# A change to a kernel

A Trainium2 kernel in raw Bass. Each change is traced through the code before it is run; then its result is given, and at the end why.

## The inputs

From the reference program:

~~~python
D_MODEL = 1024
BATCH = 1
SEQ = 128
DEPTH = 2
DEC_BATCH = 1
DEC_SEQ = 1024
PAST_LEN = 128
GRID_W = 64
N_MIXERS = 2
N_MLA = (DEPTH + 1) // 2
N_SSM = DEPTH // 2
N_MOD = 6
EPS = 1e-6
MLA_HEADS = 8
QK_NOPE = 128
QK_ROPE = 64
V_HEAD = 128
Q_LORA = 384
KV_LORA = 256
ROPE_THETA = 10000.0
ROPE_PAIRS_PER_AXIS = QK_ROPE // 4
Q_BLOCK = 128
ATTN_SCALE = (QK_NOPE + QK_ROPE) ** -0.5
D_INNER = 2 * D_MODEL
SSM_HEAD_DIM = 64
SSM_HEADS = D_INNER // SSM_HEAD_DIM
SSM_GROUPS = 4
D_STATE = 128
D_CONV = 3
CHUNK = 128
CONV_DIM = D_INNER + 2 * SSM_GROUPS * D_STATE
IN_PROJ_DIM = D_INNER + CONV_DIM + 2 * SSM_HEADS
N_EXPERTS = 16
D_FF_EXPERT = 1024
CAPACITY_FACTOR = 2
kernel_name = 'hybrid_mla_ssd_ecmoe_diffusion_step'
~~~

The reference program's inputs, by name, type and shape:

~~~text
x_prompt: float32 [1, 128, 1024]
x_sample: float32 [1, 1024, 1024]
cache_ckv: float32 [1, 1, 128, 256]
cache_krope: float32 [1, 1, 128, 64]
state_ssm: float32 [1, 1, 2, 32, 64, 128]
c: float32 [1, 1024]
c_ctx: float32 [1024]
w_mod: float32 [2, 1024, 6144]
b_mod: float32 [2, 6144]
norm1_g: float32 [2, 1024]
norm2_g: float32 [2, 1024]
final_norm_g: float32 [1024]
mla_w_dq: float32 [1, 1024, 384]
mla_q_norm_g: float32 [1, 384]
mla_w_uq: float32 [1, 384, 1536]
mla_w_dkv: float32 [1, 1024, 320]
mla_kv_norm_g: float32 [1, 256]
mla_w_ukv: float32 [1, 256, 2048]
mla_w_o: float32 [1, 1024, 1024]
ssm_w_in: float32 [1, 1024, 5184]
ssm_conv_w: float32 [1, 3072, 3]
ssm_conv_b: float32 [1, 3072]
ssm_dt_bias: float32 [1, 2, 32]
ssm_a_log: float32 [1, 2, 32]
ssm_d_skip: float32 [1, 32]
ssm_norm_g: float32 [1, 2048]
ssm_w_out: float32 [1, 2048, 1024]
moe_w_router: float32 [2, 1024, 16]
moe_w_gate: float32 [2, 16, 1024, 1024]
moe_w_up: float32 [2, 16, 1024, 1024]
moe_w_down: float32 [2, 16, 1024, 1024]
~~~

## The kernel

This version passes the check below. Parts that the changes do not touch are left out, as marked.

~~~python
from contextlib import ExitStack
import numpy as np
import concourse.bass as bass
from concourse import mybir
F32 = mybir.dt.float32
F32R = mybir.dt.float32r
U32 = mybir.dt.uint32
ACT = mybir.ActivationFunctionType
ALU = mybir.AluOpType
X = mybir.AxisListType.X
P = 128
D = 1024
KD = D // P
SEQ, DEC = 128, 1024
T = SEQ + DEC
NB = T // P
TILE = 384
NT = T // TILE
DEPTH = 2
EPS = 1e-6
HEADS, NOPE, ROPE, VD = 8, 128, 64, 128
QR, KVR = 384, 256
KQ, KKV = QR // P, KVR // P
PAST = 128
KEYS = T + PAST
SAMPLE_KEYS = PAST + DEC
SCALE = (NOPE + ROPE) ** -0.5
GRID_W = 64
THETA = 10000.0
DI = 2048
HD = 64
SH = DI // HD
SG = 4
NS = 128
HPG = SH // SG
GN = SG * NS
CONV = DI + 2 * GN
MC = CONV // P
IN_DIM = DI + CONV + 2 * SH
NE = 16
FF = 1024
# ... lines 42 to 47 stand in the diff
    def __init__(self, eng, sem, turn=0, per_turn=0, before=0):
        self.eng, self.sem, self.base, self.n = eng, sem, turn * per_turn + before, 0
    def did(self, ins):
        ins.then_inc(self.sem, 1)
        self.n += 1
    def settle(self):
        self.eng.wait_ge(self.sem, self.base + self.n)
# ... lines 55 to 60 left out
def exact_products(pe, out, left, right, first=True, last=True):
    (lh, ll), (rh, rl) = left, right
    pe.matmul(out, lh, rh, start=first, stop=False)
# ... lines 64 to 72 left out
    def sb(self, name, shape, dt=F32):
        return self.ctx.enter_context(self.nc.sbuf_tensor(f"{self.name}_{name}", shape, dt))
    def sem(self, name):
        s = self.nc.alloc_semaphore(f"{self.name}_{name}")
        self.sems.append(s)
        return s
# ... lines 79 to 88 left out
class Modulation:
    R = 4
    ROWS, COLS = 7, 6
    def __init__(self, st, g, io, l, groups, ring=4, room=None):
# ... lines 93 to 96 left out
        self.row = st.sb("m_row", [P, 512])
# ... lines 98 to 107 left out
    def tensor(self, pe, at, k0=0, k1=KD):
        PS, g = self.g.PS, self.g
        for k in range(k0, k1):
            n = KD * at + k
            if k == 0 and at:
                pe.wait_ge(self.row_ok, at)
            pe.wait_ge(self.w_in[n % self.R], 16 * (n // self.R) + 16)
            for u in range(4):
                last = pe.matmul(PS[32 * u:32 * u + 32, self.ROWS, :], g.cond[:, k], self.w[n % self.R][:, u], start=(k == 0),
                                 stop=(k == KD - 1))
            last.then_inc(self.row_mm, 1)
    def turn(self, pe, at):
        PS, g = self.g.PS, self.g
        pe.wait_ge(self.row_ok, at + 1)
        if at:
            pe.wait_ge(self.col_ok, at)
        for m in range(4):
            last = pe.transpose(PS[:, self.COLS, P * m:P * m + P], self.row[:, P * m:P * m + P], g.ident[:])
        last.then_inc(self.col_mm, 1)
    def scalar(self, act, at):
        act.wait_ge(self.row_mm, KD * at + KD)
        if at:
            act.wait_ge(self.col_mm, at)
        act.copy(self.row[:], self.g.PS[:, self.ROWS, :]).then_inc(self.row_ok, 1)
    def vector(self, dve, at):
        PS, g, l = self.g.PS, self.g, self.l
        i = self.groups[at]
        dve.wait_ge(self.col_mm, at + 1)
        bias = g.bcol[:, 48 * l + 16 * i:48 * l + 16 * i + 16].rearrange("p (u m) -> p m u", u=4)
        dve.tensor_tensor(g.modc[:, l, 16 * i:16 * i + 16, :].rearrange("p (u m) c -> p m u c", u=4),
                          PS[:, self.COLS, :].rearrange("p (m u r) -> p m u r", u=4, r=32)[:, :, :, 0:2],
                          bias.unsqueeze(3).to_broadcast([P, 4, 4, 2]), ALU.add).then_inc(self.col_ok, 1)
        dve.wait_ge(self.col_ok, at + 1)
        w, at_g = ((0, V_N1), (1, V_N2))[i > 0]
        for b0, b1, j in ((0, 1, 0), (1, NB, 1)):
            nb = b1 - b0
            if i != 2:
                m0 = (0, 24)[i]
                dve.tensor_copy(g.shift[:, l, w, :, b0:b1],
                                g.modc[:, l, m0:m0 + 8, j:j + 1].to_broadcast([P, KD, nb])).then_inc(self.done, 1)
            if i != 1:
                m0 = (8, None, 32)[i]
                dve.scalar_tensor_tensor(
# ... lines 151 to 153 left out
                    op0=ALU.add, op1=ALU.mult).then_inc(self.done, 1)
def start(nc, g, io, hT, room):
    with Stage(nc, "start") as st:
# ... lines 157 to 168 left out
        turned, ev_a, ev_d = st.sem("turned"), st.sem("ev_a"), st.sem("ev_d")
        mod = Modulation(st, g, io, 0, [0, 1], room=room)
        PS = g.PS
        def out_cols(i, u):
            return bass.ds(i * 3 * P + u * P, P)
        with nc.Block(no_gpsimd_drain=True) as block:
            @block.sync
            def _(sp):
                mod.sync(sp)
            @block.scalar
            def _(act):
                act.dma_start(rows_a[:], io["b_mod"].rearrange("l (m p) -> (l m) p", p=P)).then_inc(small, 16)
                for at, name in ((V_N1, "norm1_g"), (V_N2, "norm2_g"), (V_C, "c"), (V_QG, "mla_q_norm_g"),
                                 (V_KVG, "mla_kv_norm_g"), (V_SG, "ssm_norm_g"), (V_CB, "ssm_conv_b")):
                    rows = io[name].rearrange("l (m p) -> (l m) p", p=P)
# ... lines 184 to 204 left out
                with act.Fori(0, 3) as i:
                    for u in range(3):
                        act.wait_ge(turned, 3 * i + u + 1)
# ... lines 208 to 213 left out
            def _(pool):
                pool.memset(g.ident[:], 0.0).then_inc(made, 1)
                pool.memset(g.ones[:], 1.0).then_inc(made, 1)
                pool.wait_ge(made, 2)
                pool.affine_select(out=g.ident[:], in_=g.ident[:], compare_op=ALU.not_equal, fill=1.0, base=0,
                                   pattern=[[-1, P]], channel_multiplier=1).then_inc(made, 1)
                pool.memset(g.fold[:], 0.0).then_inc(made, 1)
                for n, base in enumerate((0, 64, -64)):
                    pool.wait_ge(made, 4 + n)
                    pool.affine_select(out=g.fold[:], in_=g.fold[:], compare_op=ALU.not_equal, fill=1.0, base=base,
                                       pattern=[[-1, P]], channel_multiplier=1).then_inc(made, 1)
                pool.affine_select(out=g.upper[:], in_=g.ones[:], compare_op=ALU.is_ge, fill=0.0, base=0,
                                   pattern=[[1, P]], channel_multiplier=-1).then_inc(made, 1)
                pool.affine_select(out=g.lower[:], in_=g.ones[:], compare_op=ALU.is_ge, fill=0.0, base=0,
                                   pattern=[[-1, P]], channel_multiplier=1).then_inc(made, 1)
            @block.tensor
            def _(pe):
                pe.wait_ge(small, 16 * 10)
                pe.wait_ge(made, 3)
                pe.transpose(PS[:, 1, 0:V_ALL], rows_b[:], g.ident[0:V_ALL, 0:V_ALL]).then_inc(turned_s, 1)
                pe.transpose(PS[:, 0, 0:96], rows_a[:], g.ident[0:96, 0:96]).then_inc(turned_s, 1)
                for j in range(3):
                    pe.transpose(PS[:, 2 + j, 0:MC], rows_c[:, j:3 * P:3], g.ident[0:MC, 0:MC]).then_inc(turned_s, 1)
# ... lines 237 to 239 left out
                def turn_block(i, u):
# ... lines 241 to 245 left out
                    last.then_inc(turned, 1)
# ... lines 247 to 256 left out
            def _(dve):
# ... lines 258 to 265 left out
                dve.tensor_scalar(ssq[:], ssq[:], 1.0 / D, EPS, ALU.mult, ALU.add).then_inc(ms, 1)
# ... lines 267 to 269 left out
                def scale_block(i, u):
                    dve.wait_ge(turned, 3 * i)
                    dve.tensor_scalar(xn[:, u], x[:, bass.ds(3 * i + u, 1), :].squeeze(1),
                                      rstd[:, bass.ds(3 * i + u, 1)], None, ALU.mult).then_inc(xn_ok, 1)
                def evacuate(i, u):
                    dve.wait_ge(turned, 3 * i + u + 1)
                    for k in range(4):
                        dve.tensor_scalar(hT[:, k, out_cols(i, u)], PS[:, 2 * u, P * k:P * k + P],
                                          g.gain[:, 0, 0, k, bass.ds(3 * i + u, 1)],
                                          g.shift[:, 0, 0, k, bass.ds(3 * i + u, 1)],
                                          ALU.mult, ALU.add).then_inc(ev_d, 1)
# ... lines 281 to 292 left out
def norm(nc, g, io, layer, which, hT=None, q=None):
    with Stage(nc, f"norm{layer}{which}") as st:
# ... lines 295 to 306 left out
        turned = st.sem("turned")
        ev_a = st.sem("ev_a")
        ev_d = st.sem("ev_d")
        PS = g.PS
        router = which == 1
        mod = None if router else Modulation(st, g, io, layer, [2])
        split = isinstance(hT, tuple)
        if router or split:
            hs = st.sb("hs", [P, 3, KD, P])
        if split:
            hi_ok, lo_ok = st.sem("hi_ok"), st.sem("lo_ok")
        if router:
            wr = st.sb("wr", [P, KD, NE])
            mx = st.sb("mx", [P, NB])
# ... lines 321 to 327 stand in the diff
            less = st.sb("less", [P, NB, NE])
            less_ok = st.sem("less_ok")
            ex_ok = st.sem("ex_ok")
            chain = st.sem("chain")
            pr_ok = st.sem("pr_ok")
            pt = st.sem("pt")
            af = st.sem("af")
        def h_out(u, i, k0, k1):
            if router or split:
                return hs[:, u, k0:k1, :]
            return hT[:, k0:k1, bass.ds(i * 3 * P + u * P, P)]
        with nc.Block(no_gpsimd_drain=True) as block:
            @block.sync
            def _(sp):
# ... lines 342 to 349 left out
                if router:
# ... lines 351 to 358 left out
            def _(act):
# ... lines 360 to 367 left out
                with act.Fori(0, 3) as i:
                    for u in range(3):
                        act.wait_ge(turned, 3 * i + u + 1)
                        if router:
# ... lines 372 to 379 left out
                        if split:
                            act.wait_ge(ev_a, 12 * i + 4 * u + 4)
                            act.wait_ge(ev_d, 12 * i + 4 * u + 4)
                            act.copy(hT[0][:, :, bass.ds(i * 3 * P + u * P, P)], hs[:, u]).then_inc(hi_ok, 1)
                if mod:
                    mod.scalar(act, 0)
# ... lines 386 to 395 stand in the diff
                dve.reciprocal(rstd[:], root[:]).then_inc(rs, 1)
                dve.wait_ge(rs, 1)
                with dve.Fori(0, 3) as i:
                    for u in range(3):
                        dve.wait_ge(turned, 3 * i)
                        if router:
# ... lines 402 to 404 left out
                    for u in range(3):
                        dve.wait_ge(turned, 3 * i + u + 1)
                        if router:
# ... lines 408 to 410 left out
                        for k in range(4):
                            dve.tensor_scalar(h_out(u, i, k, k + 1).squeeze(1), PS[:, 2 * u, P * k:P * k + P],
                                              g.gain[:, layer, which, k, bass.ds(3 * i + u, 1)],
                                              g.shift[:, layer, which, k, bass.ds(3 * i + u, 1)],
                                              ALU.mult, ALU.add).then_inc(ev_d, 1)
                if mod:
                    mod.vector(dve, 0)
                if router:
                    steps = Steps(dve, chain)
                    logits = PS[:, 6, 0:NB * NE].rearrange("p (b e) -> p b e", e=NE)
                    dve.wait_ge(lg, 3)
                    steps.alone(dve.tensor_reduce(mx[:], logits, X, ALU.max))
                    dve.tensor_tensor(less[:], logits, mx[:].unsqueeze(2).to_broadcast([P, NB, NE]),
                                      ALU.subtract).then_inc(less_ok, 1)
# ... lines 425 to 436 stand in the diff
                    with pool.Fori(0, 3) as i:
                        for u in range(3):
                            cols = bass.ds(i * 3 * P + u * P, P)
                            pool.wait_ge(hi_ok, 3 * i + u + 1)
                            pool.tensor_tensor(hT[1][:, :, cols], hs[:, u], hT[0][:, :, cols].bitcast(F32),
                                               ALU.subtract).then_inc(lo_ok, 1)
            @block.tensor
            def _(pe):
                if router:
# ... lines 446 to 448 left out
                with pe.Fori(0, 3) as i:
                    for u in range(3):
# ... lines 451 to 453 left out
                        for k in range(KD):
                            last = pe.transpose(PS[:, 2 * u + k // 4, P * (k % 4):P * (k % 4) + P],
                                                xn[:, u, P * k:P * k + P], g.ident[:])
                        last.then_inc(turned, 1)
                    if router:
                        for u in range(3):
                            pe.wait_ge(ev_a, 12 * i + 4 * u + 4)
                            pe.wait_ge(ev_d, 12 * i + 4 * u + 4)
                            for k in range(KD):
                                last = pe.matmul(PS[:, 6, bass.ds(i * 3 * NE + NE * u, NE)], hs[:, u, k], wr[:, k],
                                                 start=(k == 0), stop=(k == KD - 1))
                        last.then_inc(lg, 1)
                if mod:
                    mod.tensor(pe, 0, 4, KD)
# ... lines 468 to 477 stand in the diff
        sqr = st.sb("sqr", [P, KQ + KKV, TILE])
        root = st.sb("root", [P, 2, TILE])
        rinv = st.sb("rinv", [P, 2, TILE])
        kc = st.sb("kc", [P, TILE])
# ... lines 482 to 489 left out
        prod, sq, sums, rt, rc = st.sem("prod"), st.sem("sq"), st.sem("sums"), st.sem("rt"), st.sem("rc")
        kc_ok, fold, k2_ok, lat_ok = st.sem("kc_ok"), st.sem("fold"), st.sem("k2_ok"), st.sem("lat_ok")
        tp, cache_ok, out_ok, stored = st.sem("tp"), st.sem("cache_ok"), st.sem("out_ok"), st.sem("stored")
        hi_ok, lo_ok = st.sem("hi_ok"), st.sem("lo_ok")
        mod = Modulation(st, g, io, 0, [2], room=m.wo_whole)
        PS = g.PS
# ... lines 496 to 498 left out
        def to_split(i):
            if i is None:
                c = slice(T, KEYS)
# ... lines 502 to 506 left out
        with nc.Block(no_gpsimd_drain=True) as block:
            @block.sync
            def _(sp):
# ... lines 510 to 515 left out
                at, h = QR + KVR + ROPE, ROPE // 2
                sp.dma_start(w[:, :, at:at + h], dkv[:, :, KVR + h:KVR + ROPE]).then_inc(w_in, 16)
                sp.dma_start(w[:, :, at + h:at + ROPE], dkv[:, :, KVR:KVR + h]).then_inc(w_in, 16)
# ... lines 519 to 527 left out
            def _(pe):
# ... lines 529 to 531 left out
                pe.transpose(PS[:, 0, P * KKV:P * KKV + P], ckr[:], g.ident[:]).then_inc(tp, 1)
# ... lines 533 to 565 left out
                pe.transpose(PS[:, 0, P * KKV:P * KKV + ROPE], k2[0:ROPE, 0:P], g.ident[0:ROPE, 0:ROPE]).then_inc(tp, 1)
                mod.turn(pe, 0)
            @block.scalar
            def _(act):
                def rounded(i):
                    for pair, c, values in to_split(i):
                        act.copy(part(pair[0], c), values).then_inc(hi_ok, 1)
# ... lines 573 to 595 left out
            def _(pool):
                def rest(i, before):
                    for n, (pair, c, values) in enumerate(to_split(i)):
                        pool.wait_ge(hi_ok, before + n + 1)
                        pool.tensor_tensor(part(pair[1], c), values, part(pair[0], c).bitcast(F32), ALU.subtract).then_inc(lo_ok, 1)
                rest(None, 0)
                with pool.Fori(0, NT) as i:
                    rest(i, 3 * i + 2)
# ... lines 604 to 633 left out
    for c0, c1, at in ((0, hw, 0), (hw, hw + 32, NOPE + 32), (hw + 32, hw + 64, NOPE)):
# ... lines 635 to 638 left out
def mla_heads(nc, g, io, m, early):
    with Stage(nc, "attn") as st:
# ... lines 641 to 664 left out
        t_mm, pt_hi, pt_lo = st.sem("t_mm"), st.sem("pt_hi"), st.sem("pt_lo")
        pv_mm, ot_ok = st.sem("pv_mm"), st.sem("ot_ok")
        PS = g.PS
# ... lines 668 to 671 left out
        def before(j):
# ... lines 673 to 690 left out
        with nc.Block(no_gpsimd_drain=True) as block:
            @block.sync
            def _(sp):
                early.load(sp)
                with sp.Fori(1, HEADS) as h:
                    sp.wait_ge(w_lo, 2 * h)
                    load_q(sp, io, m, h)
                    sp.wait_ge(v_mm, h)
                    load_kv(sp, io, m, h)
            @block.tensor
            def _(pe):
# ... lines 702 to 724 left out
                def values(h, j):
# ... lines 726 to 937 left out
    half, k0 = piece
    eng.dma_start(to, w_dram.rearrange("(k p) n -> p k n", p=P)[:, k0:k0 + 4, 512 * half:512 * half + 512]).then_inc(sem, 16)
def project_out(nc, g, io, name, layer, kd, ks, w_dram, take, early):
    with Stage(nc, name) as st:
        KG = 4
# ... lines 943 to 961 left out
        PS = g.PS
        with nc.Block(no_gpsimd_drain=True) as block:
            @block.sync
            def _(sp):
                def body(n, u, b, grp):
# ... lines 967 to 972 left out
                    rows = bass.ds(b * P, P) if grp else slice(0, P)
# ... lines 974 to 1017 left out
            def _(act):
                first = [p for p in late if p in to_split]
# ... lines 1020 to 1023 left out
                for n, (half, k0) in enumerate(to_split):
                    act.wait_ge(w_in[half, k0], 16)
                    act.copy(w_hi[:, k0:k0 + KG, 512 * half:512 * half + 512], w[half, k0]).then_inc(hi_ok, 1)
# ... lines 1027 to 1032 left out
            def rest(eng, n):
                half, k0 = to_split[n]
                rows, cs = slice(k0, k0 + KG), slice(512 * half, 512 * half + 512)
# ... lines 1036 to 1039 left out
            def _(dve):
                dve.sem_inc(gated, 1)
                for j in range(2):
                    dve.tensor_copy(t[:, j].rearrange("p (k n) -> p k n", k=KD),
                                    g.modc[:, layer, 16:24, j:j + 1].to_broadcast([P, KD, P])).then_inc(gr_in, 1)
# ... lines 1045 to 1054 left out
                def body(n, u, b, grp):
# ... lines 1056 to 1061 left out
                    rows = PS[:, 2 * u:2 * u + 2, :]
                    if factor is None:
                        dve.tensor_tensor(out, rows, gate, ALU.mult).then_inc(gated, 1)
                    else:
                        dve.scalar_tensor_tensor(out=out, in0=rows, scalar=factor, in1=gate, op0=ALU.mult,
                                                 op1=ALU.mult).then_inc(gated, 1)
                    dve.wait_ge(gated, n + 2)
                    dve.tensor_tensor(x[:, u], x[:, u], t[:, u], ALU.add).then_inc(added, 1)
                block_loop(dve, body)
            @block.gpsimd
            def _(pool):
                for n in range(0, len(to_split), turns_):
                    rest(pool, n)
                def body(n, u, b, grp):
                    pool.wait_ge(added, n + 1)
                    rows = bass.ds(b * P, P) if grp else slice(0, P)
                    pool.dma_start(g.res[rows, :], x[:, u]).then_inc(saved[u], 16)
                block_loop(pool, body)
def mla_out(nc, g, io, m, early):
    def take(st, mm):
# ... lines 1082 to 1084 left out
        def scalar(act, n, u, b, grp):
            act.wait_ge(mm, n)
            cols = bass.ds(b * P, P) if grp else slice(0, P)
            act.copy(oc[:, u], m.oT[:, :, cols])
            act.copy(oc_hi[:, u], m.oT[:, :, cols]).then_inc(oc_hi_ok, 1)
        def vector(dve, n, u):
            dve.wait_ge(oc_hi_ok, n + 1)
            dve.tensor_tensor(oc_lo[:, u], oc[:, u], oc_hi[:, u].bitcast(F32), ALU.subtract).then_inc(oc_ok, 1)
        return (oc_hi, oc_lo), oc_ok, {"scalar": scalar, "vector": vector}
    project_out(nc, g, io, "wo", 0, HEADS, HEADS, io["mla_w_o"][0], take, early)
def mixture(nc, g, io, layer):
    with Stage(nc, f"mix{layer}") as st:
# ... lines 1097 to 1103 left out
                view = w[layer].rearrange("e (k p) n -> p e k n", p=P)
                sp.dma_start(buf[:, half], view[:, bass.ds(e, 1), :, 512 * half:512 * half + 512].squeeze(1)
                             ).then_inc(s[half], 16)
        mw.load = load
        choose(nc, g, io, layer, mw)
# ... lines 1109 to 1120 stand in the diff
            @block.sync
            def _(sp):
                if mod:
# ... lines 1124 to 1175 stand in the diff
        wg, wu, wg_in, wu_in = mw.wg, mw.wu, mw.wg_in, mw.wu_in
        wd = st.sb("wd", [P, 2, KD, HB])
        wd_hi, wd_lo = st.sb("wd_hi", [P, 2, KD, HB], F32R), st.sb("wd_lo", [P, 2, KD, HB], F32R)
        x_s = st.sb("x_s", [P, D])
        x_p = st.sb("x_p", [P, P])
        id_s = st.sb("id_s", [P, 2], U32)
        id_p = st.sb("id_p", [P, 2], U32)
        xT = st.sb("xT", [P, KD, CAP])
        sg = st.sb("sg", [P, KD, CAP])
        hid_hi, hid_lo = st.sb("hid_hi", [P, KD, CAP_S], F32R), st.sb("hid_lo", [P, KD, CAP_S], F32R)
        hid_p = st.sb("hid_p", [P, KD, 2, CAP_P])
# ... lines 1187 to 1200 left out
        PS = g.PS
# ... lines 1202 to 1204 left out
        def turns(eng, body):
            with eng.Fori(0, NE - 1) as e:
                body(e, True)
            body(NE - 1, False)
        def trio(bank, a, b):
            return PS[:, bank, 0:(b - a) * CAP].rearrange("p (m c) -> p m c", c=CAP)
        with nc.Block(no_gpsimd_drain=True) as block:
            @block.sync
            def _(sp):
# ... lines 1214 to 1219 left out
                with sp.Fori(1, NE) as e:
# ... lines 1221 to 1228 left out
            def _(pool):
                def gather(e, n_ids):
                    pool.tensor_copy(id_s[:, 0:1], g.row_s[:, bass.ds(e, 1)]).then_inc(id_ok, 1)
                    pool.tensor_copy(id_p[:, 0:1], g.row_p[:, bass.ds(e, 1)]).then_inc(id_ok, 1)
                    wait_alone(pool, id_ok, n_ids + 2)
                    pool.indirect_dma_start(x_s[:], None, g.normed, bass.IndirectOffsetOnAxis(ap=id_s[:, 0:1], axis=0),
                                            bounds_check=T - 1, oob_is_err=False).then_inc(xs_in, 16)
                    pool.indirect_dma_start(x_p[:], None, normed_p, bass.IndirectOffsetOnAxis(ap=id_p[:, 0:1], axis=0),
                                            bounds_check=KD * T - 1, oob_is_err=False).then_inc(xp_in, 16)
                def scatter(e, n_ids):
                    wait_alone(pool, ys_out, 16 * e)
                    pool.wait_ge(yp_out, 16 * e)
                    pool.tensor_copy(id_s[:, 1:2], g.row_s[:, bass.ds(e, 1)]).then_inc(id_ok, 1)
                    pool.tensor_copy(id_p[:, 1:2], g.row_p[:, bass.ds(e, 1)]).then_inc(id_ok, 1)
                    wait_alone(pool, id_ok, n_ids + 2)
                    wait_alone(pool, ys_ok, 2 * e + 3)
                    pool.indirect_dma_start(g.res, bass.IndirectOffsetOnAxis(ap=id_s[:, 1:2], axis=0), y_s, None,
                                            bounds_check=T - 1, compute_op=ALU.add).then_inc(ys_out, 16)
                    wait_alone(pool, yp_ok, e + 1)
                    pool.indirect_dma_start(res_p, bass.IndirectOffsetOnAxis(ap=id_p[:, 1:2], axis=0), y_p[:], None,
                                            bounds_check=KD * T - 1, compute_op=ALU.add).then_inc(yp_out, 16)
                def rest_of_down(e):
                    for n in range(4):
                        half, ks = n // 2, slice(4 * (n % 2), 4 * (n % 2) + 4)
                        wait_alone(pool, dhi_ok, 4 * e + n + 1)
                        pool.tensor_tensor(wd_lo[:, half, ks], wd[:, half, ks], wd_hi[:, half, ks].bitcast(F32),
                                           ALU.subtract).then_inc(dlo_ok, 1)
# ... lines 1256 to 1266 left out
                pool.wait_ge(ys_out, 16 * NE)
                pool.wait_ge(yp_out, 16 * NE)
            @block.tensor
            def _(pe):
                def tokens(e, up_read):
# ... lines 1272 to 1278 left out
                    pe.transpose(PS[:, 3, 0:P], x_p[:], g.ident[:]).then_inc(x_mm, 1)
# ... lines 1280 to 1414 left out
def ssm_gate_and_steps(nc, g, io, hT, q):
    with Stage(nc, "ssmz") as st:
# ... lines 1417 to 1430 left out
        diff = st.sb("diff", [P, 2, NB, SH])
# ... lines 1432 to 1438 left out
        PS = g.PS
# ... lines 1440 to 1452 left out
            def _(sp):
                sp.dma_start(bias[:], io["ssm_dt_bias"][0].rearrange("d h -> (d h)").partition_broadcast(P)).then_inc(small, 16)
                sp.dma_start(alog[:], io["ssm_a_log"][0].rearrange("d h -> (d h)").partition_broadcast(P)).then_inc(small, 16)
                sp.dma_start(q.skip[:], io["ssm_d_skip"][0].partition_broadcast(P)).then_inc(small, 16)
                for u in range(2):
                    sp.dma_start(w[:, u], w_dram[:, :, WZ * u:WZ * u + WZ]).then_inc(w_in[u], 16)
                sp.dma_start(q.conv_w0, w_dram[:, :, DI:DI + P]).then_inc(q.conv_w0_in, 16)
                with sp.Fori(1, NC_ // 2) as i:
                    for u in range(2):
                        sp.wait_ge(lo_ok, 2 * i + u - 1)
                        sp.dma_start(w[:, u], w_dram[:, :, bass.ds(i * 2 * WZ + WZ * u, WZ)]).then_inc(w_in[u], 16)
            @block.gpsimd
            def _(pool):
                with pool.Fori(0, NC_ // 2) as i:
                    for u in range(2):
                        for b in range(NB):
                            pool.wait_ge(z_ok, 2 * NB * i + NB * u + b + 1)
                            pool.dma_start(g.z[P * b:P * b + P, bass.ds(i * 2 * WZ + WZ * u, WZ)], zs[:, b % 3]
                                           ).then_inc(z_out[b % 3], 16)
                for s in z_out:
                    pool.wait_ge(s, 16 * NC_ * NB // 3)
# ... lines 1474 to 1600 left out
def ssm_conv(nc, g, io, hT, q):
    with Stage(nc, "conv") as st:
# ... lines 1603 to 1617 left out
        acc_ok, silu_ok, tp, ta_ok, td_ok = st.sem("acc_ok"), st.sem("silu_ok"), st.sem("tp"), st.sem("ta_ok"), st.sem("td_ok")
        saved_t = [st.sem("saved_t0"), st.sem("saved_t1")]
        saved_c = [st.sem("saved_c0"), st.sem("saved_c1")]
        PS = g.PS
# ... lines 1622 to 1630 left out
        with nc.Block(no_gpsimd_drain=True) as block:
            @block.sync
            def _(sp):
                def load(m, s):
                    sp.dma_start(w[s], w_dram[:, :, bass.ds(m * P + DI, P)]).then_inc(w_in[s], 16)
                load(1, 1)
                load_states(sp, io, q)
                with sp.Fori(1, MC // 2) as i:
                    for s in range(2):
                        sp.wait_ge(lo_ok, 2 * i + s - 1)
                        load(2 * i + s, s)
                for s in saved_t:
                    sp.wait_ge(s, 16 * 10)
                for d, b in ((0, 1), (1, DEC // P)):
                    load_block(sp, g, q.st_x0[:, d], q.st_b0[:, d], q.st_in0[d], slice(P * b, P * b + P))
# ... lines 1646 to 1670 left out
            def _(pe):
# ... lines 1672 to 1681 left out
                def turn(i, v):
                    pe.wait_ge(silu_ok, 4 * i + v + 1)
                    pe.wait_ge(td_ok, 8 * i + 2 * v)
                    pe.wait_ge(ta_ok, 4 * i + v)
                    for b in range(NB):
                        if b == 8:
                            pe.wait_ge(td_ok, 8 * i + 2 * v + 1)
                        last = pe.transpose(PS[:, 6 + b // 4 % 2, P * (b % 4):P * (b % 4) + P], act_[:, v % 2, cols(b)], g.ident[:])
                        if b in (3, 7, 8):
                            last.then_inc(tp, 1)
# ... lines 1692 to 1702 left out
            def _(act):
# ... lines 1704 to 1726 left out
                def turned(i, v):
# ... lines 1728 to 1750 left out
            def _(dve):
# ... lines 1752 to 1769 left out
                def turned(i, v):
# ... lines 1771 to 1795 left out
def ssm_states(nc, g, io, q):
    NQ = DEC // P
    with Stage(nc, "states") as st:
# ... lines 1799 to 1814 left out
        PS = g.PS
# ... lines 1816 to 1821 left out
        def rows(b, n):
# ... lines 1823 to 1825 left out
            def _(sp):
                def body(n, u, bs):
                    for d in range(2):
                        sp.wait_ge(s_mm[d], n)
                        load_block(sp, g, x[u][:, d], b_[u][:, d], x_in[d][u], rows(bs[d], n))
                for d, b in ((0, 2), (1, DEC // P - 1)):
                    load_block(sp, g, x1[:, d], b1[:, d], x_in[d][1], slice(P * b, P * b + P))
                with sp.Fori(1, NQ // 2) as i:
                    for u in range(2):
                        body(2 * i + u, u, (2 * i + u + 1, i * -2 + NQ - u))
                body(NQ, 0, (0, 0))
                load_products(sp, g, q, slice(0, P), 0)
                load_x(sp, g, q, slice(0, P), 0)
            @block.gpsimd
            def _(pool):
                def body(n, u, bs):
                    for d in range(2):
                        pool.wait_ge(x_in[d][u], 16 * n + 32 - 16 * u)
                        pool.wait_ge(s_mm[d], n + 1)
                        te = q.toend[:, d, bass.ds(bs[d], 1)] if n is not NQ else q.toend[:, d, 0:1]
                        pool.tensor_tensor(xw[:, d].rearrange("p (h c) -> p h c", c=HD),
                                           x[u][:, d].rearrange("p (h c) -> p h c", c=HD),
                                           te.squeeze(1).unsqueeze(2).to_broadcast([P, SH, HD]), ALU.mult).then_inc(xw_ok[d], 1)
                loop(pool, body)
# ... lines 1850 to 1922 left out
def ssm_outputs(nc, g, io, q, early):
    with Stage(nc, "ssd") as st:
# ... lines 1925 to 1945 left out
        yd_mm, off_mm, t_ok, y_ok = st.sem("yd_mm"), st.sem("off_mm"), st.sem("t_ok"), st.sem("y_ok")
        y_out = [st.sem("y_out0"), st.sem("y_out1")]
        PS = g.PS
        def heads(ap):
            return ap.rearrange("p (h c) -> p h c", c=HD)
        def at(t, d, n, h0=0, h1=SH):
# ... lines 1952 to 1959 left out
        with nc.Block(no_gpsimd_drain=True) as block:
            @block.sync
            def _(sp):
# ... lines 1963 to 1965 left out
                def loads(n, u):
                    rows = bass.ds(n * P, P)
# ... lines 1968 to 2028 left out
            def _(pool):
                pool.affine_select(out=tri[:, 0], in_=g.ones[:], compare_op=ALU.is_gt, fill=0.0, base=0,
                                   pattern=[[-1, P]], channel_multiplier=1).then_inc(tri_ok, 1)
                pool.affine_select(out=tri[:, 1], in_=g.ones[:], compare_op=ALU.is_gt, fill=0.0, base=0,
                                   pattern=[[1, P]], channel_multiplier=-1).then_inc(tri_ok, 1)
# ... lines 2034 to 2036 left out
                def build(n, u, k, first=False, dirs=(0, 1)):
                    pool.wait_ge(step_ok, 2 * n + 2)
                    for d in dirs:
# ... lines 2040 to 2043 left out
                        for part in range(2):
                            last = pool.affine_select(out=seg[:, k % 2, d, part],
                                                      in_=step[:, u, d, part, HPG * k:HPG * k + HPG].unsqueeze(2).to_broadcast([P, HPG, P]),
                                                      compare_op=ALU.is_ge, fill=0.0, base=0, pattern=[[0, HPG], [up, P]],
                                                      channel_multiplier=-up)
# ... lines 2049 to 2161 left out
def ssm_out(nc, g, io, q, early):
    KI, KS = DI // P, 4
    def take(st, mm):
# ... lines 2165 to 2176 left out
        tp, ya_ok, yd_ok, yT_ok = st.sem("tp"), st.sem("ya_ok"), st.sem("yd_ok"), st.sem("yT_ok")
        PS = g.PS
        def col(t, b, grp):
            return t[:, bass.ds(b, 1)] if grp else t[:, 0:1]
        def sync(sp, n, u, b, grp):
            rows = bass.ds(b * P, P) if grp else slice(0, P)
# ... lines 2183 to 2200 left out
        def scalar(act, n, u, b, grp):
            act.wait_ge(gt_ok, n + 1)
            act.wait_ge(sq_ok, n + 1)
            act.activation(xs[:], y[:, u], ACT.Square, accum_out=col(ssq, b, grp)).then_inc(sq_ok, 1)
            act.wait_ge(tp, 2 * n + 4)
            act.wait_ge(mm, n)
            for k in range(KI // 2, KI):
                last = act.activation(yT[:, u, k], PS[:, 4 + k // 4, P * (k % 4):P * (k % 4) + P], ACT.Copy,
                                      scale=g.vcol[:, V_SG + k:V_SG + k + 1])
            last.then_inc(ya_ok, 1)
            act.wait_ge(yd_ok, n + 1)
            act.wait_ge(ya_ok, n + 1)
            act.copy(y_hi[:, u], yT[:, u, 0:KS]).then_inc(hi_ok, 1)
            act.wait_ge(ms_ok, n + 1)
            act.activation(col(root, b, grp), col(ssq, b, grp), ACT.Sqrt).then_inc(root_ok, 1)
        def tensor(pe, n, u):
            if isinstance(n, int) and n == 0:
                pe.sem_inc(tp, 2)
            wait_alone(pe, gt_ok, n + 1)
            pe.wait_ge(yT_ok, n)
            for k in range(KI):
                last = pe.transpose(PS[:, 4 + k // 4, P * (k % 4):P * (k % 4) + P], y[:, u, P * k:P * k + P], g.ident[:])
                if k % 8 == 7:
                    last.then_inc(tp, 1)
        def vector(dve, n, u):
            gate(dve, n, u, q.skips[:, bass.ds(n + 1, 1), :].squeeze(1))
            dve.wait_ge(tp, 2 * n + 3)
# ... lines 2228 to 2233 left out
            dve.tensor_tensor(y_lo[:, u], yT[:, u, 0:KS], y_hi[:, u].bitcast(F32), ALU.subtract).then_inc(yT_ok, 1)
        def factor(dve, n, u, b, grp):
            dve.wait_ge(sq_ok, n + 2)
            dve.tensor_scalar(col(ssq, b, grp), col(ssq, b, grp), 1.0 / DI, EPS, ALU.mult, ALU.add).then_inc(ms_ok, 1)
# ... lines 2238 to 2244 left out
def final_norm(nc, g, io):
    with Stage(nc, "final") as st:
# ... lines 2247 to 2255 left out
        with nc.Block(no_gpsimd_drain=True) as block:
            @block.sync
            def _(sp):
                for i in range(3):
                    sp.dma_start(x[:, 3 * i:3 * i + 3], g.res.rearrange("(b p) d -> p b d", p=P)[:, 3 * i:3 * i + 3]
                                 ).then_inc(x_in[i], 16)
                    if i == 0:
                        sp.dma_start(gain[:], io["final_norm_g"].partition_broadcast(P)).then_inc(gain_in, 16)
                sp.wait_ge(y_ok, 1)
                sp.dma_start(io["y_prompt"][0], x[:, 0]).then_inc(y_out, 16)
                for b in range(1, NB):
                    sp.wait_ge(y_ok, b + 1)
                    sp.dma_start(io["y_sample"][0, P * (b - 1):P * b], x[:, b]).then_inc(y_out, 16)
                sp.wait_ge(y_out, 16 * NB)
            @block.scalar
            def _(act):
                for i in range(3):
                    act.wait_ge(x_in[i], 16)
                    for b in range(3 * i, 3 * i + 3):
                        if b:
                            act.wait_ge(sq, b)
                        act.activation(junk[:], x[:, b], ACT.Square, accum_out=ssq[:, b:b + 1]).then_inc(sq, 1)
                    act.wait_ge(ms, i + 1)
                    act.activation(root[:, 3 * i:3 * i + 3], ssq[:, 3 * i:3 * i + 3], ACT.Sqrt).then_inc(rt, 1)
            @block.vector
            def _(dve):
                for i in range(3):
                    c = slice(3 * i, 3 * i + 3)
                    dve.wait_ge(sq, 3 * i + 3)
                    dve.tensor_scalar(ssq[:, c], ssq[:, c], 1.0 / D, EPS, ALU.mult, ALU.add).then_inc(ms, 1)
                    dve.wait_ge(rt, i + 1)
                    dve.reciprocal(rstd[:, c], root[:, c]).then_inc(rs, 1)
                    dve.wait_ge(rs, i + 1)
                    if i == 0:
                        dve.wait_ge(gain_in, 16)
                    for b in range(3 * i, 3 * i + 3):
                        dve.scalar_tensor_tensor(out=x[:, b], in0=x[:, b], scalar=rstd[:, b:b + 1], in1=gain[:],
                                                 op0=ALU.mult, op1=ALU.mult).then_inc(y_ok, 1)
class Shared:
    pass
def build(nc, io):
    g = Shared()
    ctx = ExitStack()
    with ctx:
        def sb(name, shape, dt=F32):
            return ctx.enter_context(nc.sbuf_tensor(name, shape, dt))
        g.PS = ctx.enter_context(nc.psum_tensor("banks", [P, 8, 512], F32))
        g.ident = sb("ident", [P, P])
# ... lines 2304 to 2314 left out
        g.row_s = sb("row_s", [P, NE], U32)
        g.row_p = sb("row_p", [P, NE], U32)
        g.gate_s = sb("gate_s", [P, NE])
        g.gate_p = sb("gate_p", [P, NE])
        g.res = nc.dram_tensor("res", [T, D], F32, kind="Internal").ap()
        g.normed = nc.dram_tensor("normed", [T, D], F32, kind="Internal").ap()
        g.z, g.xs, g.y, g.btok, g.bT, g.cT, g.hin = (
            nc.dram_tensor("d_" + name, shape, F32, kind="Internal").ap()
            for name, shape in (("z", [T, DI]), ("xs", [T, DI]), ("y", [T, DI]), ("btok", [T, GN]),
                                ("bT", [GN, T]), ("cT", [GN, T]), ("hin", [2, NB, P, DI])))
        m = Shared()
        assert KD == HEADS
        with (nc.sbuf_tensor("hT_oT", [P, HEADS, T], F32) as hT,
              nc.sbuf_tensor("wo_whole", [P, 2, 4, 512], F32) as wo_whole):
            m.oT, m.wo_whole = hT, wo_whole
            with ExitStack() as c:
                def mb(name, shape, dt=F32):
                    return c.enter_context(nc.sbuf_tensor(name, shape, dt))
                m.q_pair = [mb("q" + half, [P, KQ, T], F32R) for half in ("_hi", "_lo")]
# ... lines 2334 to 2336 left out
                m.rope = mb("rope", [P, T])
                m.wq, m.wkv = mb("attn_wq", [P, KQ, 2 * P]), mb("attn_wkv", [P, KKV, 2 * P])
                m.attn_ahead = Ahead(nc, "attn_ahead")
                m.wq_in, m.wkv_in = m.attn_ahead.sem("wq_in"), m.attn_ahead.sem("wkv_in")
                start(nc, g, io, hT, m.wo_whole)
                mla_project(nc, g, io, hT, m)
# ... lines 2343 to 2349 stand in the diff
        with ExitStack() as c:
            def qb(name, shape):
                return c.enter_context(nc.sbuf_tensor(name, shape, F32))
            q.dt, q.da, q.grow, q.toend, q.dec = (qb("q" + n, [P, 2, NB, SH]) for n in ("dt", "da", "grow", "toend", "dec"))
            q.skip = qb("qskip", [P, SH])
# ... lines 2355 to 2369 left out
            with nc.sbuf_tensor("h_hi", [P, KD, T], F32R) as h_hi, nc.sbuf_tensor("h_lo", [P, KD, T], F32R) as h_lo:
# ... lines 2371 to 2374 left out
            with (nc.sbuf_tensor("ssd_x", [P, 2, DI], F32) as q.ssd_x, nc.sbuf_tensor("ssd_hin", [P, 2, 2, DI], F32) as q.ssd_hin,
# ... lines 2376 to 2380 left out
                places = {p: q.wout[:, n] for n, p in enumerate([(0, 0), (0, 4), (0, 8), (0, 12), (1, 0)])}
# ... lines 2382 to 2391 left out
_OUTS = [("y_prompt", (1, SEQ, D)), ("y_sample", (1, DEC, D)), ("new_ckv", (1, 1, SEQ, KVR)),
         ("new_krope", (1, 1, SEQ, ROPE)), ("new_ssm", (1, 1, 2, SH, HD, NS))]
def rope_table():
    rows = DEC // GRID_W
    row = np.repeat(np.arange(rows), GRID_W).astype(np.float32)
    col = np.tile(np.arange(GRID_W), rows).astype(np.float32)
    pairs = ROPE // 4
    inv = np.float32(THETA) ** (-np.arange(pairs, dtype=np.float32) / np.float32(pairs))
    ang = np.concatenate([row[:, None] * inv, col[:, None] * inv], axis=-1).astype(np.float32)
# ... lines 2401 to 2423 left out
~~~

## The check

Each version is built for the chip and then run in the instruction-level simulator with its race detector on. The run must end, and the outputs must be finite and agree with the reference within bounds. A version can fail by a data race, a semaphore race, a deadlock, NaN or inf, wrong values, a read of memory that it has not written, or a refusal by the build. The simulator fills memory that was never written with NaN and refuses most reads of bytes that still belong to an earlier tile.

## Change 1, to the kernel above

~~~diff
--- before.py
+++ after.py
@@ -42,6 +42,8 @@
 CAP_S = 2 * DEC // NE
 CAP_P = 2 * SEQ // NE
 CAP = CAP_S + CAP_P
+HALF = DEC // 2
+LANES = 32 + NE
 V_N1, V_N2, V_CTX, V_C, V_QG, V_KVG, V_SG, V_CB = 0, 16, 32, 40, 48, 51, 53, 69
 V_ALL = V_CB + MC
 class Steps:
@@ -321,7 +323,7 @@
             ex = st.sb("ex", [P, NB, NE])
             tot = st.sb("tot", [P, NB])
             inv = st.sb("inv", [P, NB])
-            pr = st.sb("pr", [P, NB, NE])
+            pr = st.sb("pr", [P, NB, 32])
             wr_in = st.sem("wr_in")
             saved = [st.sem(f"saved{u}") for u in range(3)]
             lg = st.sem("lg")
@@ -386,10 +388,14 @@
                 if router:
                     act.wait_ge(less_ok, 1)
                     act.activation(ex[:], less[:], ACT.Exp).then_inc(ex_ok, 1)
+                    act.wait_ge(af, 2)
                     act.wait_ge(pt, 2)
-                    act.copy(g.aff[:, 4 * P:8 * P], PS[0:NE, 1, :]).then_inc(af, 1)
+                    act.copy(g.aff[32:LANES, 0:HALF], PS[32:LANES, 1, :]).then_inc(af, 1)
             @block.vector
             def _(dve):
+                if router:
+                    dve.memset(g.aff[:], 0.0).then_inc(af, 1)
+                    dve.memset(pr[:], 0.0).then_inc(af, 1)
                 dve.wait_ge(sq, NB)
                 dve.tensor_scalar(ssq[:], ssq[:], 1.0 / D, EPS, ALU.mult, ALU.add).then_inc(ms, 1)
                 dve.wait_ge(rt, 1)
@@ -425,12 +431,13 @@
                     dve.wait_ge(ex_ok, 1)
                     steps.alone(dve.tensor_reduce(tot[:], ex[:], X, ALU.add))
                     steps.alone(dve.reciprocal(inv[:], tot[:]))
-                    dve.tensor_tensor(pr[:], ex[:], inv[:].unsqueeze(2).to_broadcast([P, NB, NE]),
+                    dve.wait_ge(af, 2)
+                    dve.tensor_tensor(pr[:, :, 0:NE], ex[:], inv[:].unsqueeze(2).to_broadcast([P, NB, NE]),
                                       ALU.mult).then_inc(pr_ok, 1)
                     dve.wait_ge(pt, 1)
-                    dve.tensor_copy(g.aff[:, 0:4 * P], PS[0:NE, 0, :]).then_inc(af, 1)
+                    dve.tensor_copy(g.aff[0:NE, 0:HALF], PS[0:NE, 0, :]).then_inc(af, 1)
                     dve.wait_ge(pt, 3)
-                    dve.tensor_copy(g.aff[:, 8 * P:T], PS[0:NE, 2, 0:P]).then_inc(af, 1)
+                    dve.tensor_copy(g.aff[0:NE, HALF:HALF + SEQ], PS[0:NE, 2, 0:P]).then_inc(af, 1)
             if split:
                 @block.gpsimd
                 def _(pool):
@@ -468,10 +475,12 @@
                     mod.turn(pe, 0)
                 if router:
                     pe.wait_ge(pr_ok, 1)
-                    for b in range(NB):
-                        last = pe.transpose(PS[0:NE, b // 4, P * (b % 4):P * (b % 4) + P], pr[:, b], g.ident[:])
-                        if b in (3, 7, 8):
+                    for b in range(1, NB):
+                        lane, c = (0, P * (b - 1)) if b < 5 else (32, P * (b - 5))
+                        last = pe.matmul(PS[lane:lane + 32, lane // 32, c:c + P], pr[:, b], g.ident[:], start=True, stop=True)
+                        if b in (4, 8):
                             last.then_inc(pt, 1)
+                    pe.transpose(PS[0:32, 2, 0:P], pr[:, 0], g.ident[:]).then_inc(pt, 1)
 def mla_project(nc, g, io, hT, m):
     with Stage(nc, "proj") as st:
         w = st.sb("w", [P, KD, QR + KVR + 2 * ROPE])
@@ -1109,12 +1118,20 @@
         experts(nc, g, io, layer, mw)
 def choose(nc, g, io, layer, mw):
     with Stage(nc, f"topk{layer}") as st:
-        at = st.sb("at", [NE, CAP], U32)
-        vals = st.sb("vals", [NE, CAP])
-        rows = st.sb("rows", [NE, CAP])
+        at = st.sb("at", [LANES, CAP], U32)
+        vals = st.sb("vals", [LANES, CAP])
+        rows = st.sb("rows", [LANES, CAP])
+        first_row = st.sb("first_row", [LANES, 1])
+        flip = st.sb("flip", [P, P])
+        turned = st.sb("turned", [P, 2, 2, NE])
+        pairs = st.sb("pairs", [P, 2, 2, NE])
+        better = st.sb("better", [P, NE])
+        diff = st.sb("diff", [P, NE])
         rows_p = st.sb("rows_p", [NE, KD, CAP_P])
         vals_p = st.sb("vals_p", [NE, KD, CAP_P])
         chain, cast, picked, tp, out = st.sem("chain"), st.sem("cast"), st.sem("picked"), st.sem("tp"), st.sem("out")
+        flip_ok, halves_ok, t_mm, t_ok = st.sem("flip_ok"), st.sem("halves_ok"), st.sem("t_mm"), st.sem("t_ok")
+        f_mm, f_ok, chosen = st.sem("f_mm"), st.sem("f_ok"), st.sem("chosen")
         PS = g.PS
         mod = Modulation(st, g, io, layer + 1, [0, 1]) if layer + 1 < DEPTH else None
         with nc.Block(no_gpsimd_drain=True) as block:
@@ -1124,52 +1141,84 @@
                     mod.sync(sp)
                 mw.load(sp, 0, 0)
                 mw.load(sp, 0, 1)
-            if mod:
-                @block.scalar
-                def _(act):
-                    for at in range(2):
-                        mod.scalar(act, at)
+            @block.gpsimd
+            def _(pool):
+                pool.memset(flip[:], 0.0).then_inc(flip_ok, 1)
+                pool.wait_ge(flip_ok, 1)
+                pool.affine_select(out=flip[:], in_=flip[:], compare_op=ALU.not_equal, fill=1.0, base=1 - P, pattern=[[1, P]],
+                                   channel_multiplier=1).then_inc(flip_ok, 1)
+            @block.scalar
+            def _(act):
+                if mod:
+                    for n in range(2):
+                        mod.scalar(act, n)
+                act.wait_ge(t_mm, 1)
+                act.copy(turned[:].rearrange("p a b e -> p (a b e)"), PS[:, 0, 0:4 * NE]).then_inc(t_ok, 1)
             @block.vector
             def _(dve):
-                def rounds(values, first, count, before):
+                def rounds(values, lanes, first, count, before):
                     steps = Steps(dve, chain, before=before)
                     for i in range(count):
-                        best, found = (t[:, first + 8 * i:first + 8 * i + 8] for t in (vals, at))
+                        best, found = (t[0:lanes, first + 8 * i:first + 8 * i + 8] for t in (vals, at))
                         steps.did(dve.max(best, values))
                         wait_alone(dve, chain, steps.base + 3 * i + 1)
                         steps.did(dve.max_index(found, best, values))
                         wait_alone(dve, chain, steps.base + 3 * i + 2)
                         steps.did(dve.match_replace(values, best, values, -1.0))
                         steps.settle()
-                rounds(g.aff[:, SEQ:T], 0, CAP_S // 8, 0)
+                for half in range(2):
+                    dve.memset(first_row[32 * half:LANES], float(SEQ + HALF * half)).then_inc(cast, 1)
+                    dve.wait_ge(cast, half + 1)
+                rounds(g.aff[:, 0:HALF], LANES, 0, CAP_S // 8, 0)
+                dve.tensor_copy(rows[:, 0:CAP_S], at[:, 0:CAP_S]).then_inc(cast, 1)
+                dve.wait_ge(cast, 3)
+                dve.tensor_scalar(rows[:, 0:CAP_S], rows[:, 0:CAP_S], first_row[:], None, ALU.add).then_inc(halves_ok, 1)
                 if mod:
                     mod.vector(dve, 0)
-                rounds(g.aff[:, 0:SEQ], CAP_S, CAP_P // 8, 3 * CAP_S // 8)
-                dve.tensor_copy(rows[:], at[:]).then_inc(cast, 1)
-                dve.wait_ge(cast, 1)
+                rounds(g.aff[0:NE, HALF:HALF + SEQ], NE, CAP_S, CAP_P // 8, 3 * CAP_S // 8)
+                dve.tensor_copy(rows[0:NE, CAP_S:CAP], at[0:NE, CAP_S:CAP]).then_inc(cast, 1)
+                dve.wait_ge(cast, 4)
                 for k in range(KD):
-                    dve.tensor_scalar(rows_p[:, k], rows[:, CAP_S:CAP], float(KD), float(k), ALU.mult, ALU.add).then_inc(picked, 1)
-                dve.tensor_copy(vals_p[:], vals[:, CAP_S:CAP].unsqueeze(1).to_broadcast([NE, KD, CAP_P])).then_inc(picked, 1)
-                dve.tensor_scalar(rows[:, 0:CAP_S], rows[:, 0:CAP_S], float(SEQ), None, ALU.add).then_inc(picked, 1)
+                    dve.tensor_scalar(rows_p[:, k], rows[0:NE, CAP_S:CAP], float(KD), float(k), ALU.mult, ALU.add).then_inc(picked, 1)
+                dve.tensor_copy(vals_p[:], vals[0:NE, CAP_S:CAP].unsqueeze(1).to_broadcast([NE, KD, CAP_P])).then_inc(picked, 1)
                 if mod:
                     mod.vector(dve, 1)
+                dve.wait_ge(f_mm, 1)
+                dve.tensor_copy(pairs[:].rearrange("p a b e -> p (a b e)"), PS[:, 1, 0:4 * NE]).then_inc(f_ok, 1)
+                dve.wait_ge(f_ok, 1)
+                (row_a, val_a), (row_b, val_b) = ((pairs[:, h, 0], pairs[:, h, 1]) for h in range(2))
+                dve.tensor_tensor(better[:], val_a, val_b, ALU.is_ge).then_inc(chosen, 1)
+                dve.tensor_tensor(diff[:], row_a, row_b, ALU.subtract).then_inc(chosen, 1)
+                dve.tensor_tensor(g.gate_s[:], val_a, val_b, ALU.max).then_inc(out, 1)
+                dve.wait_ge(chosen, 2)
+                dve.tensor_tensor(diff[:], diff[:], better[:], ALU.mult).then_inc(chosen, 1)
+                dve.wait_ge(chosen, 3)
+                dve.tensor_tensor(g.row_s[:], diff[:], row_b, ALU.add).then_inc(out, 1)
                 dve.wait_ge(tp, 1)
-                dve.tensor_copy(g.row_s[:], PS[:, 0, 0:NE]).then_inc(out, 1)
-                dve.tensor_copy(g.gate_s[:], PS[:, 0, NE:2 * NE]).then_inc(out, 1)
-                dve.tensor_copy(g.row_p[:], PS[:, 0, 2 * NE:3 * NE]).then_inc(out, 1)
-                dve.tensor_copy(g.gate_p[:], PS[:, 0, 3 * NE:4 * NE]).then_inc(out, 1)
+                dve.tensor_copy(g.row_p[:], PS[:, 2, 0:NE]).then_inc(out, 1)
+                dve.tensor_copy(g.gate_p[:], PS[:, 2, NE:2 * NE]).then_inc(out, 1)
             @block.tensor
             def _(pe):
                 if mod:
-                    for at in range(2):
-                        mod.tensor(pe, at)
-                        mod.turn(pe, at)
-                pe.wait_ge(picked, KD + 2)
+                    for n in range(2):
+                        mod.tensor(pe, n)
+                        mod.turn(pe, n)
+                pe.wait_ge(halves_ok, 1)
+                for h in range(2):
+                    lanes = slice(32 * h, 32 * h + NE)
+                    for j, t in enumerate((rows, vals)):
+                        last = pe.transpose(PS[:, 0, NE * (2 * h + j):NE * (2 * h + j) + NE], t[lanes, 0:CAP_S], g.ident[lanes, lanes])
+                last.then_inc(t_mm, 1)
+                pe.wait_ge(t_ok, 1)
+                pe.wait_ge(flip_ok, 2)
+                for h, order in ((0, g.ident), (1, flip)):
+                    last = pe.matmul(PS[:, 1, 2 * NE * h:2 * NE * h + 2 * NE], order[:], turned[:, h].rearrange("p b e -> p (b e)"),
+                                     start=True, stop=True)
+                last.then_inc(f_mm, 1)
+                pe.wait_ge(picked, KD + 1)
                 ident = g.ident[0:NE, 0:NE]
-                pe.transpose(PS[:, 0, 0:NE], rows[:, 0:CAP_S], ident)
-                pe.transpose(PS[:, 0, NE:2 * NE], vals[:, 0:CAP_S], ident)
-                pe.transpose(PS[:, 0, 2 * NE:3 * NE], rows_p[:].rearrange("e k c -> e (k c)"), ident)
-                pe.transpose(PS[:, 0, 3 * NE:4 * NE], vals_p[:].rearrange("e k c -> e (k c)"), ident).then_inc(tp, 1)
+                pe.transpose(PS[:, 2, 0:NE], rows_p[:].rearrange("e k c -> e (k c)"), ident)
+                pe.transpose(PS[:, 2, NE:2 * NE], vals_p[:].rearrange("e k c -> e (k c)"), ident).then_inc(tp, 1)
 def experts(nc, g, io, layer, mw):
     with Stage(nc, f"moe{layer}") as st:
         HB = 512
@@ -2343,7 +2392,7 @@
                 early = EarlyWeights(nc, "wo", io["mla_w_o"][0], {p: wo_whole[:, n] for n, p in enumerate([(0, 0), (0, 4)])})
                 mla_heads(nc, g, io, m, early)
             mla_out(nc, g, io, m, early)
-        g.aff = sb("aff", [NE, T])
+        g.aff = sb("aff", [LANES, HALF + SEQ])
         norm(nc, g, io, 0, 1)
         mixture(nc, g, io, 0)
         q = Shared()
~~~

### Trace

**Step 1, the hunks.**
- Constants: HALF = 512, LANES = 48.
- `norm`, router: `pr` becomes [128, 9, 32]. DVE memsets `g.aff` and `pr` on `af`. ACT copies bank 1, partitions 32:48. DVE copies bank 0 and bank 2, partitions 0:16.
- `norm`, PE: blocks 1..8 go by identity matmul to banks 0 and 1, block 0 by transpose to bank 2. `pt` still counts to 3.
- `choose`: wider `at`, `vals`, `rows`, new buffers, and seven new semaphores. Pool builds `flip`, ACT always has a block, and DVE merges two sorted halves. PE gets transposes (bank 0), matmuls (bank 1) and final transposes (bank 2).
- `build`: `g.aff` becomes [48, 640].

**Step 2, space.** `g.aff` falls from 4608 to 2560 bytes per partition. `pr` grows by 576 in `norm`. `choose` adds 4 + 512 + 256 + 256 + 64 + 64 = 1156. Both additions are below the 2048 saved while `aff` lives.

**Step 3, `af` in `norm`.** Can another increment stand in for a memset? The count reaches 2 only by the two DVE memsets. DVE's copies come after `dve.wait_ge(af, 2)` and `pt`. ACT's copy follows its own `act.wait_ge(af, 2)` and `pt` 2, and `pt` depends on `pr_ok`, which comes after DVE's wait. So the threshold has one possible source. The same waits order the zero fills before all partial writes of `pr` and `aff`.

**Step 4, PE in `norm`.** b=1 gives lane 0, bank 0, c=0. b=4 gives c=384 and `pt`=1. b=5 gives lane 32, bank 1, c=0. b=8 gives c=384 and `pt`=2. Block 0 then makes `pt`=3. Each product is [128,32].T @ [128,128] = [32,128], one bank, output start partition 0 or 32. Each `start=True` clears written-bits, not data, as the Trainium skill's PSUM page states, and no group stays open, so b=1's data survives b=2. DVE reads bank 0 after `pt` 1, when PE has moved to bank 1. ACT reads bank 1 after `pt` 2, with PE in bank 2. DVE reads bank 2 after `pt` 3. Earlier readers of banks 0..2 are covered by the `ev_a` and `ev_d` waits before the logits, followed by `lg` and `pr_ok`.

**Step 5, contents of `aff`.** Partitions 0:16 hold sample tokens 0..511, partitions 32:48 tokens 512..1023, and 0:16 at columns 512:640 the prompt. Partitions 16:32 are read by `rounds(g.aff[:, 0:HALF], LANES, ...)`; the memset wrote them. Their zeros give meaningless but finite picks, and the later slices 0:16 and 32:48 skip them. Multiplying by 1 and adding zeros keeps fp32 affinities.

**Step 6, the rounds.** CAP_S/8 = 16 rounds bring `chain` to 48. In round 0 the waits are 1, 2, settle 3; in round 7: 22, 23, 24; in round 15: 46, 47, 48. The second call has before=48 and two rounds, ending at 54. Columns 128:144 of `vals` and `at` are disjoint from what PE reads for the halves (0:128).

**Step 7, `cast` and first rows.** The memset of [0:48] to 128 makes 1 and is waited for. The memset of [32:48] to 640 makes 2 and is waited for. The copy makes 3, waited before the in-place add with `first_row`. The prompt copy makes 4, waited before `rows_p`. `picked` gets eight plus one = KD + 1, the number PE waits for; the removed sample offset addition is now under `halves_ok`.

**Step 8, the flip.** The predicate is 1 − 128 + p + j, so ones stand where p + j = 127. Pool's memset is waited with `flip_ok` 1 and PE waits for 2. The matmul gives output slot s half B's slot 127 − s. With both halves descending, max(A[s], B[127−s]) over 128 slots is the top 128 of the union. `better` picks the row by the same comparison: (row_a − row_b)·better + row_b, integers up to 1151, exact in fp32. Slot order changes, but row and gate share the slot.

**Step 9, layouts and operands.** Bank 0 columns are 16·(2h+j), matching `turned[:, h, j]`. Bank 1 columns are 32h..32h+32, matching `pairs`. DVE's merge inputs are all SBUF, starting at partition 0. The GpSimd work touches SBUF only. `g.ident[32:48, 32:48]` is a true 16×16 identity at the operand's start partition.

**Step 10, do the bank 0 transposes collide?** For h=0 the contraction is partitions 0:16, for h=1 partitions 32:48. They are different row tiles writing all quadrants of bank 0, with no wait between. The PSUM page says TensorE writes from different row tiles of one tiling mode into one bank × quadrant can collide on the chip. Columns are disjoint (0:32 against 32:64), so no bytes race; matmuls also start and end in program order by the tensor engine page. Nothing printed shows that the simulator's detector models two PE instructions of one queue as a conflict. This stays an open hardware hazard and the main risk.

**Step 11, other bank pairs in `choose`.** ACT reads bank 0 after `t_mm`; PE next writes bank 1 after `t_ok`. DVE reads bank 1 after `f_mm`, while PE may write bank 2. DVE reads bank 2 after `tp`. Modulation uses banks 6 and 7.

**Step 12, deadlock for layer 0.** PE: tensor 0, turn 0, tensor 1, then turn 1, which needs `col_ok` 1 from DVE's `mod.vector(dve, 0)`. DVE reaches that after the big rounds without needing PE's halves. ACT finishes both scalars, then waits for `t_mm`. DVE's `vector(1)` needs only `turn` 1. Then PE: halves, ACT `t_ok`, PE `f_mm`, DVE `f_ok`. No cycle. In layer 1, with no modulation, the chain is shorter.

**Step 13, merge hazards.** `better` and `diff` bring `chosen` to 2, waited before the in-place multiply; 3 is waited before `g.row_s`. `f_ok` guards `pairs`.

**Step 14, weighing.** Counts, contents and order close. The riskiest access is the pair of row-tile transposes into bank 0, closed only by disjoint columns and PE program order. If it is flagged, the failure would be a bank conflict. The forecast is a pass.

Verdict before the run: it passes the check (chance of passing: 72 in 100).

### Result

The version failed with a data race.

~~~text
PsumBankConflict: PSUM bank conflict (core 0): PE WRITE(banks) and the earlier PE WRITE(banks) both use PSUM bank 0, partitions 0-31, and nothing orders them: the earlier instruction is PE instruction #4260 and engine PE is only synchronized with PE instructions through #4254. PSUM collision: two Tensor Engine matmuls from different row tiles (stationary operands at SBUF partitions 0 and 32, tiling mode 32x128) write the same PSUM bank quadrant (partitions 0-127 and 0-127) without ordering. The PE array runs different row tiles of one tiling mode concurrently; on trn2 this is NRT error 1004 (PSUM_COLLISION) at 4 or more fp32 columns per matmul and silently wrong sums at 1-2 columns.
Prior Instruction I-4365 :  PE Matmult out=[dt.float32@banks_set+16:[[4096, 128], [1, 16]]] in=[dt.float32@ident_set:[[128, 16], [1, 16]], dt.float32@topk0_vals_set:[[144, 16], [1, 128]]] start_tensor_calc=True stop_tensor_calc=True is_transpose=True tile_size=(32, 128) tile_position=(0, 0) 
Current Instruction I-4366 :  PE Matmult out=[dt.float32@banks_set+32:[[4096, 128], [1, 16]]] in=[dt.float32@ident_set+4128:[[128, 16], [1, 16]], dt.float32@topk0_rows_set+4608:[[144, 16], [1, 128]]] start_tensor_calc=True stop_tensor_calc=True is_transpose=True tile_size=(32, 128) tile_position=(32, 0) 
~~~

## Trying a fix

Step 10 found this pair. Prior I-4365 transposes `vals` with operands at partition 0; current I-4366 transposes `rows` with operands at partition 32. Both write bank 0. PE #4260 is unwaited because synchronization reaches only #4254; a completion wait between the halves is needed.

~~~diff
--- before.py
+++ after.py
@@ -1153,5 +1153,5 @@
                     for n in range(2):
                         mod.scalar(act, n)
-                act.wait_ge(t_mm, 1)
+                act.wait_ge(t_mm, 2)
                 act.copy(turned[:].rearrange("p a b e -> p (a b e)"), PS[:, 0, 0:4 * NE]).then_inc(t_ok, 1)
             @block.vector
@@ -1207,7 +1207,9 @@
                 for h in range(2):
                     lanes = slice(32 * h, 32 * h + NE)
+                    if h:
+                        pe.wait_ge(t_mm, 1)
                     for j, t in enumerate((rows, vals)):
                         last = pe.transpose(PS[:, 0, NE * (2 * h + j):NE * (2 * h + j) + NE], t[lanes, 0:CAP_S], g.ident[lanes, lanes])
-                last.then_inc(t_mm, 1)
+                    last.then_inc(t_mm, 1)
                 pe.wait_ge(t_ok, 1)
                 pe.wait_ge(flip_ok, 2)
~~~

The first half's last transpose raises `t_mm` to 1, and PE waits for that before writing from partition 32. The second half raises it to 2, where ACT now reads all four groups. PE's wait has its increment ahead of it, so no cycle arises, and no space or bank is added. The final transposes share one row tile. A fault in the merge or its values, hidden so far, is the remaining risk; a pass is likely. Chance of passing: 88 in 100.

The patched version passed the check.

The pass bears out the wait on `t_mm` as a cure in the simulator; the patched version was not run on a chip. The half at partition 32 now starts only after the last transpose of the half at partition 0, so the patch gives up their overlap on PE. The merge of the halves stays whole. The new count of 2 for ACT was tested only together with the wait.

## Why change 1 failed

The rule that decides the case is on the Trainium skill's PSUM page, and the message repeats it: TensorE writes from different row tiles of one tiling mode into one bank and quadrant need ordering by software. It goes by bank and quadrant, so disjoint columns do not help. Before the change, all four closing transposes took operands from partition 0, hence one row tile.

A chip would be harmed too: the PSUM page measured error 1004 at 4 or more fp32 columns per matmul, and these write 16. This kernel was not run on a chip.

The trace in hindsight. Step 10 went wrong. It identified the exact pair of row tiles and cited the page's warning, then left it as "an open hardware hazard", saying that "Nothing printed shows that the simulator's detector models two PE instructions of one queue as a conflict". The PSUM page already says that software must synchronise different row tiles on one bank, which was reason enough to expect a failure from a check that counts data races.

The step also leaned on "Columns are disjoint" and on program order of matmuls. The page's rule is by bank and quadrant, and the row-tile warning is given in spite of in-order issue, so neither closes the question. The slice `32 * h`, the fixed bank 0 and 16 columns per transpose, with no wait in the loop, were enough to settle it beforehand.

Step 14 repeated the error by calling the risk "closed only by disjoint columns and PE program order" and forecasting a pass. The patched version adds a wait between the halves and raises the count for which ACT waits, and it passes.

To carry over. When a change makes TensorE instructions of one tiling mode with a contraction of at most 64 rows take operands from different row tiles, check that the different row tiles write different PSUM banks or quadrants, or are ordered by a wait or an explicit drain. Disjoint columns and PE queue order do not separate them.
